# A change to a kernel

A Trainium2 kernel in Tile. Each change is traced through the code before it is run; then its result is given, and at the end why.

## The inputs

From the reference program:

~~~python
D_MODEL = 1024
BATCH = 1
SEQ = 512
DEPTH = 2
N_MIXERS = 2
N_A_LAYERS = (DEPTH + 1) // 2
N_B_LAYERS = DEPTH // 2
HG_EXPAND = 128
HG_HEADS = D_MODEL // HG_EXPAND
HG_KDIM = HG_EXPAND
HG_VDIM = D_MODEL // HG_HEADS
HG_CHUNK = 32
ATT_HEAD_DIM = 128
ATT_HEADS = D_MODEL // ATT_HEAD_DIM
DILATED_GROUPS = ((128, 1), (512, 4), (2048, 16))
N_GROUPS = len(DILATED_GROUPS)
ATT_QKV_COLS = N_GROUPS * 3 * ATT_HEADS * ATT_HEAD_DIM
ROPE_THETA = 500000.0
ROPE_DIM = ATT_HEAD_DIM // 4
D_FF = -(-(8 * D_MODEL) // (3 * 256)) * 256
NORM_EPS = 1e-6
kernel_name = 'hybrid_hgrn2_dilated_attn_block'
_drawn_inputs = setup_inputs
def setup_inputs(seed: int = 0) -> dict:
    key = jax.random.key(seed)
    ks = jax.random.split(key, 16)
    D = D_MODEL
    nrm = jax.random.normal
    x = nrm(ks[0], (BATCH, SEQ, D), jnp.float32)
    c = nrm(ks[1], (BATCH, D), jnp.float32)
    offset = jax.random.randint(ks[2], (BATCH, 1), 0, 1024, dtype=jnp.int32)
    positions = offset + jnp.arange(SEQ, dtype=jnp.int32)[None, :]
    ada_w = nrm(ks[3], (DEPTH, D, 6 * D), jnp.float32) * (0.5 * D ** -0.5)
    ada_b = nrm(ks[4], (DEPTH, 6 * D), jnp.float32) * 0.02
    norm_g = 1.0 + 0.05 * nrm(ks[5], (DEPTH, 4, D), jnp.float32)
    hgrn_w_in = nrm(ks[6], (N_A_LAYERS, D, 4 * D), jnp.float32) * D ** -0.5
    hgrn_lower_bounds = 1.0 + 0.5 * nrm(ks[7], (N_A_LAYERS, D), jnp.float32)
    hgrn_norm_g = 1.0 + 0.05 * nrm(ks[8], (N_A_LAYERS, D), jnp.float32)
    hgrn_w_out = nrm(ks[9], (N_A_LAYERS, D, D), jnp.float32) * D ** -0.5
    attn_w_in = nrm(ks[10], (N_B_LAYERS, D, ATT_QKV_COLS), jnp.float32) * D ** -0.5
    attn_w_out = nrm(ks[11], (N_B_LAYERS, D, D), jnp.float32) * D ** -0.5
    ffn_w_in = nrm(ks[12], (DEPTH, D, 2 * D_FF), jnp.float32) * D ** -0.5
    ffn_w_out = nrm(ks[13], (DEPTH, D_FF, D), jnp.float32) * D_FF ** -0.5
    return {'x': x, 'c': c, 'positions': positions, 'ada_w': ada_w, 'ada_b': ada_b,
            'norm_g': norm_g, 'hgrn_w_in': hgrn_w_in, 'hgrn_lower_bounds': hgrn_lower_bounds,
            'hgrn_norm_g': hgrn_norm_g, 'hgrn_w_out': hgrn_w_out, 'attn_w_in': attn_w_in,
            'attn_w_out': attn_w_out, 'ffn_w_in': ffn_w_in, 'ffn_w_out': ffn_w_out}
def setup_inputs(seed=0):
    import zlib
    import numpy as np
    out = dict(_drawn_inputs(seed))
    spreads = {}
    factors = {}
    for name, (base, spread) in spreads.items():
        noise = np.random.default_rng([zlib.crc32(name.encode()), seed]).standard_normal(out[name].shape)
        drawn = base * np.exp(spread * noise) if base else spread * noise
        out[name] = jnp.asarray(drawn.astype(out[name].dtype))
    for name, factor in factors.items():
        out[name] = (out[name] * factor).astype(out[name].dtype)
    return out
~~~

## The kernel

This version passes the check below. Parts that the changes do not touch are left out, as marked.

~~~python
from contextlib import ExitStack
import numpy as np
import concourse.bass as bass
import concourse.tile as tile
from concourse import mybir
from concourse.masks import make_identity
F32 = mybir.dt.float32
F32R = mybir.dt.float32r
I32 = mybir.dt.int32
AF = mybir.ActivationFunctionType
OP = mybir.AluOpType
AX = mybir.AxisListType
P = 128
S = 512
D = 1024
KT = D // P
NT = S // P
DFF = 2816
NF = DFF // P
NH = 8
EPS = 1e-6
NEG = -1e30
PRIO = 600
SCALE = 128 ** -0.5
TWO_PI = 2.0 * np.pi
C1 = 6.28125
C2 = float(np.float32(int((TWO_PI - C1) * 2 ** 21) / 2 ** 21))
C3 = float(np.float32(TWO_PI - C1 - C2))
MAGIC = 12582912.0
class Stream:
    def __init__(self, nc, pool, items, raws, parts):
        self.nc, self.pool, self.items, self.raws, self.parts = nc, pool, items, raws, parts
        self.loaded = 0
        self.done = 0
        self.raw = {}
        self.ready = []
        self.wpos = [i for i, it in enumerate(items) if it[0] == "w"]
        self.taken = 0
    def _load(self, i):
        kind, src = self.items[i][:2]
        t = self.pool.tile([P, 2048], F32, name=f"raw{i}", tag="raw", bufs=self.raws)
# ... lines 42 to 51 left out
    def load_next(self):
        self._load(self.loaded)
        self.loaded += 1
    def _fill(self):
        while self.loaded < len(self.items) and self.loaded < self.done + self.raws:
            self._load(self.loaded)
            self.loaded += 1
    def process_to(self, end):
        while self.done < end:
            self._fill()
            i = self.done
            kind = self.items[i][0]
            t = self.raw.pop(i)
            if kind == "w":
                hi = self.pool.tile([P, 2048], F32R, name=f"hi{i}", tag="hi", bufs=self.parts)
                lo = self.pool.tile([P, 2048], F32R, name=f"lo{i}", tag="lo", bufs=self.parts)
                n = 4 if self.taken == 0 and not self.ready else 1
                for k in range(n):
                    sl = slice(k * 2048 // n, (k + 1) * 2048 // n)
                    self.nc.scalar.copy(hi[:, sl], t[:, sl])
                    self.nc.vector.tensor_sub(lo[:, sl], t[:, sl], hi[:, sl].bitcast(F32))
                self.ready.append((hi, lo))
            else:
                self.items[i][2](t)
            self.done += 1
        self._fill()
    def take(self, ahead=None):
        ahead = self.parts - 1 if ahead is None else ahead
        k = min(self.taken + ahead, len(self.wpos) - 1)
        self.process_to(self.wpos[k] + 1)
        if k == len(self.wpos) - 1:
            self.process_to(len(self.items))
        self.taken += 1
        return self.ready.pop(0)
class Fillers:
    def __init__(self):
        self.at = {}
        self.n = 0
    def add(self, when, fn):
        self.at.setdefault(max(when, self.n), []).append(fn)
    def tick(self):
        for fn in self.at.pop(self.n, []):
            fn()
        self.n += 1
    def drain(self):
        while self.at:
            self.tick()
def block_kernel(tc, x, c, positions, ada_w, ada_b, norm_g, hgrn_w_in, lower, hgrn_norm_g, hgrn_w_out,
                 attn_w_in, attn_w_out, ffn_w_in, ffn_w_out, inv_freq, out):
    nc = tc.nc
    act, dve, pool, pe = nc.scalar, nc.vector, nc.gpsimd, nc.tensor
    x2, out2 = x[0], out[0]
    V4 = lambda t: t.rearrange("p (a b) -> p a b", a=4)
    with ExitStack() as ctx:
        base = ctx.enter_context(tc.tile_pool(name="base", bufs=1))
        wp = ctx.enter_context(tc.tile_pool(name="weights", bufs=1))
        psum = ctx.enter_context(tc.tile_pool(name="psum", bufs=1, space=bass.MemoryType.PSUM))
        dpool = ctx.enter_context(tc.tile_pool(name="scratch", bufs=1, space=bass.MemoryType.DRAM))
        uid = [0]
        def bank(tag):
            uid[0] += 1
            return psum.tile([P, 512], F32, name=f"ps_{tag}{uid[0]}", tag=tag, bufs={"mm": 4, "a": 2, "b": 2}[tag])
        def fresh(p, shape, tag, bufs=1, dt=F32):
            uid[0] += 1
            return p.tile(shape, dt, name=f"{tag}{uid[0]}", tag=tag, bufs=bufs)
        hx = ctx.enter_context(ExitStack())
        otp = hx.enter_context(tc.tile_pool(name="h_ot", bufs=1))
        pre = ctx.enter_context(ExitStack())
        sp = pre.enter_context(tc.tile_pool(name="start", bufs=1))
        pos_i = sp.tile([32, S], I32, name="pos_i")
        act.dma_start(pos_i, positions.broadcast_to((32, S)))
        invf = sp.tile([32, 1], F32, name="invf")
        act.dma_start(invf, inv_freq)
        rowsB = sp.tile([88, P], F32, name="rowsB")
        act.dma_start(rowsB[80:88, :], c.rearrange("o (k p) -> (o k) p", p=P))
        act.dma_start(rowsB[0:64, :], norm_g.rearrange("l v (k p) -> (l v k) p", p=P))
        act.dma_start(rowsB[64:72, :], hgrn_norm_g.rearrange("o (k p) -> (o k) p", p=P))
        act.dma_start(rowsB[72:80, :], lower.rearrange("o (k p) -> (o k) p", p=P))
        rowsA = sp.tile([96, P], F32, name="rowsA")
        act.dma_start(rowsA, ada_b.rearrange("l (v p) -> (l v) p", p=P))
        h = base.tile([P, NT, D], F32, name="h")
        for t in range(NT):
            nc.sync.dma_start(h[:, t], x2[t * P:(t + 1) * P, :])
        ident = base.tile([P, P], F32, name="ident")
        make_identity(nc, ident)
        ones = base.tile([P, P], F32, name="ones")
        pool.memset(ones, 1.0)
        expo = base.tile([P, 4], F32, name="expo")
        pool.memset(expo, -0.5)
        causal = base.tile([P, P], F32, name="causal")
        pool.affine_select(causal, ones, [[1, P]], OP.is_ge, 0.0, base=0, channel_multiplier=-1)
        epsb = base.tile([P, 1], F32, name="epsb")
        pool.memset(epsb, EPS)
        tb = bank("a")
        pe.transpose(tb[:, 0:88], rowsB, ident[0:88, 0:88])
        smallB = base.tile([P, 88], F32, name="smallB")
        dve.tensor_copy(smallB, tb[:, 0:88])
        ngc = lambda l, v: smallB[:, (l * 4 + v) * 8:(l * 4 + v + 1) * 8]
        hng = smallB[:, 64:72]
        ta = bank("a")
        pe.transpose(ta[:, 0:96], rowsA, ident[0:96, 0:96])
        adab = base.tile([P, 96], F32, name="adab")
        dve.tensor_copy(adab, ta[:, 0:96])
        abc = lambda l, v: adab[:, (l * 6 + v) * 8:(l * 6 + v + 1) * 8]
        cond = base.tile([P, 8], F32, name="cond")
        act.activation(cond, smallB[:, 80:88], AF.Sigmoid)
        dve.tensor_mul(cond, cond, smallB[:, 80:88])
        lbt = sp.tile([P, 4, 8], F32, name="lbt")
        low = smallB[:, 72:80]
        dve.tensor_sub(lbt[:, 0], low, low)
        act.activation(lbt[:, 1], lbt[:, 0], AF.Exp)
        dve.reciprocal(lbt[:, 2], lbt[:, 1])
        dve.tensor_mul(lbt[:, 2], lbt[:, 2], lbt[:, 1])
        lb = base.tile([P, 8], F32, name="lb")
        dve.tensor_sub(lb, lbt[:, 2], lbt[:, 2])
        omlb = base.tile([P, 8], F32, name="omlb")
        dve.tensor_scalar(omlb, lb, -1.0, 1.0, op0=OP.mult, op1=OP.add)
        cs = base.tile([32, 2, S], F32, name="cs")
        sgn = sp.tile([32, 1], F32, name="sgn")
        pool.affine_select(sgn, ones[0:32, 0:1], [[0, 1]], OP.is_ge, -1.0, base=-16, channel_multiplier=1)
        cols = base.tile([P, 8, 8], F32, name="cols")
        accs = {}
        gates = {}
        def ada_chunk(l, v, hf, kq):
            both = (l, v) in ((0, 2), (0, 4), (0, 3), (1, 2))
            def run(raw):
                if kq == 0:
                    accs[l, v, hf] = fresh(base, [P, 512], "acc", 2)
                a = accs[l, v, hf]
                r = V4(raw)
                for k in range(2 if both else 4):
                    kt = kq * 4 + k
                    sc = cond[:, kt:kt + 1]
                    if kt == 0:
                        dve.tensor_scalar(a, r[:, k], sc, None, op0=OP.mult)
                    else:
                        dve.scalar_tensor_tensor(a, r[:, k], sc, a, op0=OP.mult, op1=OP.add)
                if both:
                    for k in (2, 3):
                        pool.tensor_scalar(r[:, k], r[:, k], cond[:, kq * 4 + k:kq * 4 + k + 1], 0.0, op0=OP.mult, op1=OP.add)
                    pool.tensor_add(r[:, 2], r[:, 2], r[:, 3])
                    pool.tensor_add(a, a, r[:, 2])
# ... lines 194 to 196 left out
        def ada_item(l, v, hf, kq):
            src = ada_w[l, kq * 512:(kq + 1) * 512, v * D + hf * 512:v * D + (hf + 1) * 512]
            return ("ada", src.rearrange("(k p) n -> p k n", p=P), ada_chunk(l, v, hf, kq))
        def to_col(dst, rows, k):
            jk = fresh(base, [P, P], "diag", 1)
            dve.tensor_tensor_reduce(jk, rows[:, k * P:(k + 1) * P], ident, 1.0, 0.0, OP.mult, OP.add, dst)
        def col_done(l, v, sl):
            dst = cols[:, l * 4 + v - (1 if v > 2 else 0), sl]
            dve.tensor_add(dst, dst, abc(l, v)[:, sl])
            if v in (1, 4):
                dve.scalar_tensor_tensor(dst, dst, 1.0, ngc(l, 0 if v == 1 else 2)[:, sl], op0=OP.add, op1=OP.mult)
        def col_fin(l, v, hf):
            def run(_=None):
                a = accs.pop((l, v, hf))
                for k in range(4):
                    c = l * 4 + v - (1 if v > 2 else 0)
                    to_col(cols[:, c, hf * 4 + k:hf * 4 + k + 1], a, k)
                col_done(l, v, slice(hf * 4, hf * 4 + 4))
            return run
        def row_fin(l, v, hf):
            def run(raw):
                if hf == 0:
                    gates[l, v] = fresh(base, [P, D], "gate", 1)
                g = gates[l, v][:, hf * 512:(hf + 1) * 512]
                dve.tensor_add(g, accs.pop((l, v, hf)), raw[:, 0:512])
                dve.scalar_tensor_tensor(g, g, 1.0, raw[:, 512:D], op0=OP.add, op1=OP.mult)
            return run
        def fin_item(l, v, hf):
            if v not in (2, 5):
                return ("do", None, col_fin(l, v, hf))
            sl = slice(hf * 512, (hf + 1) * 512)
            b = ada_b[l:l + 1, v * D + hf * 512:v * D + (hf + 1) * 512].broadcast_to((P, 512))
            n = norm_g[l, v // 2 if v == 2 else 3:(2 if v == 2 else 4), sl].broadcast_to((P, 512))
            return ("rows", (b, n), row_fin(l, v, hf))
        def ada_seq(*vecs):
            res, last = [], None
            for l, v in vecs:
                for hf in range(2):
                    res.append([ada_item(l, v, hf, 0)])
                    res.append(([fin_item(*last)] if last else []) + [ada_item(l, v, hf, 1)])
                    last = (l, v, hf)
            return res + [[], [fin_item(*last)]]
        def win(w, c0, n=256):
            return ("w", w[:, c0:c0 + n].rearrange("(k p) n -> p k n", p=P))
        def wtok(w, kq, c0):
            return ("w", w[kq * 512:(kq + 1) * 512, c0:c0 + 512].rearrange("(k p) n -> p k n", p=P))
        def wrow(w, j):
            return ("w", w[j * 256:(j + 1) * 256, :].rearrange("(k p) n -> p k n", p=P))
        def weave(ws, others, first, every=1):
            res, o = [], list(others)
            for i, w in enumerate(ws):
                res.append(w)
                if i >= first and (i - first) % every == 0 and o:
                    res += o.pop(0)
            return res + [i for g in o for i in g]
        items = []
        W = hgrn_w_in[0]
        hg = []
        hg_v = [("w", W[q * 256:(q + 1) * 256, 2 * D:3 * D].rearrange("(k p) n -> p k n", p=P)) for q in range(4)]
        for p in range(4):
            hg += [win(W, D + p * 256), win(W, p * 256)]
        for p in range(4):
            hg.append(win(W, 3 * D + p * 256))
        hg_o = [wtok(hgrn_w_out[0], kq, hf * 512) for hf in range(2) for kq in range(2)]
        def ffn_ws(l):
            a = []
            for j in range(NF // 2):
                a += [win(ffn_w_in[l], j * 256), win(ffn_w_in[l], DFF + j * 256)]
            return a, [wrow(ffn_w_out[l], j) for j in range(NF // 2)]
        items += hg_v + weave(hg, ada_seq((0, 2), (0, 4), (0, 3)), 0)
        items += hg_o
        f0a, f0b = ffn_ws(0)
        items += weave(f0a + f0b[:6], ada_seq((0, 5), (1, 1), (1, 0), (1, 4), (1, 3)), 2) + f0b[6:]
        AW = attn_w_in[0]
        def av(g, hf):
            return [wtok(AW, kq, (g * 3 + 2) * D + hf * 512) for kq in range(2)]
        def aqk(g, hd):
            return ("w", tuple(AW[:, (g * 3 + k) * D + hd * P:(g * 3 + k) * D + (hd + 1) * P].rearrange(
                "(k p) n -> p k n", p=P) for k in range(2)))
        at = []
        order = []
        for hd in range(NH):
# ... lines 279 to 293 left out
        st = Stream(nc, wp, items, 2, 3)
        fl = Fillers()
        uh = base.tile([P, KT, S], F32R, name="uh")
        ul = base.tile([P, KT, S], F32R, name="ul")
        def split(hi, lo, src):
            act.copy(hi, src)
            dve.tensor_sub(lo, src, hi.bitcast(F32))
        def three(ps, ah, al, bh, bl, start, stop):
            pe.matmul(ps, ah, bh, start=start, stop=False)
            pe.matmul(ps, ah, bl, start=False, stop=False)
            pe.matmul(ps, al, bh, start=False, stop=stop)
        def block(whi, wlo, c0, width, ps=None, tok=slice(0, S)):
            ps = bank("mm") if ps is None else ps
            for kt in range(KT):
                a = kt * width + c0
                three(ps[:, tok], whi[:, a:a + P], wlo[:, a:a + P], uh[:, kt, tok], ul[:, kt, tok], kt == 0, kt == KT - 1)
            return ps
        def rstd_of(dst, ss, n, pl, k):
            v = fresh(pl, [P, k], "rv", 2)
            dve.tensor_scalar(v, ss, 1.0 / n, EPS, op0=OP.mult, op1=OP.add)
            pool.tensor_tensor(dst, v, expo[:, 0:k], op=OP.pow)
        def norm_rows(pl, t):
            xn = fresh(pl, [P, D], "xn", 2)
            ss = fresh(pl, [P, 1], "ss", 2)
            act.activation(xn, h[:, t], AF.Square, accum_out=ss)
            r = fresh(pl, [P, 1], "rr", 2)
            rstd_of(r, ss, D, pl, 1)
            dve.tensor_scalar(xn, h[:, t], r, None, op0=OP.mult)
            return xn
        def to_u(pl, t, xn, l, which):
            A = cols[:, l * 4 + (1 if which == 0 else 3)]
            B = cols[:, l * 4 + (0 if which == 0 else 2)]
            u = fresh(pl, [P, KT, P], "u", 1)
            tok = slice(t * P, (t + 1) * P)
            for q in range(2):
# ... lines 329 to 341 left out
                pool.tensor_sub(ul[:, q4, tok], u[:, q4], uh[:, q4, tok].bitcast(F32))
        def add_back(pl, t, ys, gate):
            ss = fresh(pl, [P, 2], "ss2", 2)
            yg = fresh(pl, [P, D], "yg", 2)
# ... lines 346 to 353 left out
            dve.scalar_tensor_tensor(h[:, t], yg, r, h[:, t], op0=OP.mult, op1=OP.add)
        def finish(pl, t, ys, gate, nxt):
            add_back(pl, t, ys, gate)
            if nxt is None:
                nc.sync.dma_start(out2[t * P:(t + 1) * P, :], h[:, t])
                return None
            return norm_rows(pl, t)
        late = []
        def end_turns():
            while late:
                late.pop(0)()
            turns.close()
        turns = ctx.enter_context(ExitStack())
        def tail(side, mm, gate, nxt):
            xns = {}
            uid[0] += 1
            pl = turns.enter_context(tc.tile_pool(name=f"turn{uid[0]}", bufs=1, side=side))
            def turn(t):
                to_u(pl, t, xns.pop(t), *nxt)
            for t in range(NT):
                ys, rest = mm(t)
                if nxt and t >= 2:
                    turn(t - 2)
                rest()
                with tc.high_priority(offset=PRIO):
                    xns[t] = finish(pl, t, ys, gate, nxt)
            if nxt:
                late.extend([lambda: turn(2), lambda: turn(3)])
        def mixer_out(oT, core, main, side, gate, nxt):
            aux = ExitStack()
            uid[0] += 1
            roll = aux.enter_context(tc.tile_pool(name=f"roll{uid[0]}", bufs=1, side=bass.opposite_side(side)))
            y0 = [bank("mm") for _ in range(NT)]
            for kq in range(2):
                whi, wlo = st.take()
                for k in range(4):
                    kt = kq * 4 + k
                    oh, ol = fresh(roll, [P, S], "oh", 2, F32R), fresh(roll, [P, S], "ol", 2, F32R)
                    split(oh, ol, oT[:, kt])
                    for t in range(NT):
                        tok = slice(t * P, (t + 1) * P)
                        w = slice(k * 512, (k + 1) * 512)
                        three(y0[t], oh[:, tok], ol[:, tok], whi[:, w], wlo[:, w], kt == 0, kt == 7)
                    fl.tick()
                if kq == 0:
                    fl.drain()
            core.close()
            pl = aux.enter_context(tc.tile_pool(name=f"wide{uid[0]}", bufs=1, side=bass.opposite_side(side)))
            oh = pl.tile([P, KT, S], F32R, name=f"ohall{uid[0]}")
            ol = pl.tile([P, KT, S], F32R, name=f"olall{uid[0]}")
            for kt in range(KT):
                split(oh[:, kt], ol[:, kt], oT[:, kt])
            main.close()
            ws = [st.take(), st.take(1)]
            def mm(t):
                y1 = bank("a" if t % 2 == 0 else "b")
                tok = slice(t * P, (t + 1) * P)
                def some(kts):
                    for kt in kts:
                        whi, wlo = ws[kt // 4]
                        w = slice((kt % 4) * 512, (kt % 4 + 1) * 512)
                        three(y1, oh[:, kt, tok], ol[:, kt, tok], whi[:, w], wlo[:, w], kt == 0, kt == 7)
                some(range(3))
                return [y0[t], y1], lambda: some(range(3, 8))
            tail(side, mm, gate, nxt)
            aux.close()
        def ffn(l, nxt, side):
            with ExitStack() as fx:
                mx = fx.enter_context(ExitStack())
                mp = mx.enter_context(tc.tile_pool(name=f"mid{l}", bufs=1, side=side))
                midt = mp.tile([P, NF, S], F32, name=f"mid{l}")
                mid = lambda f: midt[:, f]
                with tc.tile_pool(name=f"sg{l}", bufs=1, side=side) as sgp:
                    for j in range(NF // 2):
                        if j == 0:
                            ws = [st.take(), st.take(1)]
                            pss = [bank("mm") for _ in range(4)]
                            for th in range(2):
                                for i in range(4):
                                    if i in (1, 3) and th == 0:
                                        late.pop(0)()
                                    block(*ws[i // 2], (i % 2) * P, 256, pss[i], slice(th * 256, (th + 1) * 256))
                            end_turns()
                        else:
                            pss = []
                            for i in range(2):
                                w = st.take()
                                pss += [block(*w, k * P, 256) for k in range(2)]
                        for k in range(2):
                            sg = fresh(sgp, [P, S], "sg", 4)
                            act.activation(sg, pss[k], AF.Silu)
                            dve.tensor_mul(mid(2 * j + k), pss[2 + k], sg)
                fl.drain()
                roll = fx.enter_context(tc.tile_pool(name=f"roll{l}", bufs=1, side=bass.opposite_side(side)))
                y0 = [bank("mm") for _ in range(NT)]
                y1 = [bank("a"), bank("b"), bank("a"), bank("b")]
                parts = {}
                def part(f):
                    oh, ol = fresh(roll, [P, S], "oh", 5, F32R), fresh(roll, [P, S], "ol", 5, F32R)
                    split(oh, ol, mid(f))
                    parts[f] = (oh, ol)
                NJ = NF // 2
                part(0)
                part(1)
                def prods(t, f, w, k):
                    oh, ol = parts[f]
                    tok = slice(t * P, (t + 1) * P)
                    for n, y in ((0, y0[t]), (1, y1[t])):
                        a = slice(k * D + n * 512, k * D + (n + 1) * 512)
                        three(y, oh[:, tok], ol[:, tok], w[0][:, a], w[1][:, a], f == 0, f == NF - 1)
# ... lines 464 to 474 left out
                def mm(t):
                    def some(ks):
                        for k in ks:
                            prods(t, NF - 4 + k, ws[k // 2], k % 2)
                    some(range(2))
                    return [y0[t], y1[t]], lambda: some(range(2, 4))
                tail(side, mm, gates.pop((l, 5)), nxt)
        first = {}
        for q in range(4):
            for v in (1, 0):
                t = fresh(sp, [P, 2048], "first", 4)
                src = ada_w[0, :, v * D + q * 256:v * D + (q + 1) * 256]
                nc.sync.dma_start(t.rearrange("p (a b) -> p a b", a=KT), src.rearrange("(k p) n -> p k n", p=P))
                first[v, q] = t
            if q < 2:
                st.load_next()
        a0 = sp.tile([32, S], F32, name="a0")
        a1 = sp.tile([32, S], F32, name="a1")
        dve.tensor_copy(a0, pos_i)
        dve.tensor_scalar(a0, a0, invf, None, op0=OP.mult)
        dve.tensor_scalar(a1, a0, float(np.float32(1.0 / TWO_PI)), MAGIC, op0=OP.mult, op1=OP.add)
        dve.tensor_scalar(a1, a1, MAGIC, None, op0=OP.subtract)
        for cc in (C1, C2, C3):
            dve.scalar_tensor_tensor(a0, a1, -cc, a0, op0=OP.mult, op1=OP.add)
        dve.tensor_scalar(a0, a0, float(np.float32(3.1415925)), -float(np.float32(3.1415925)), op0=OP.min, op1=OP.max)
        act.activation(cs[:, 1], a0, AF.Sin)
        act.activation(a1, a0, AF.Sin, scale=0.5)
        dve.tensor_mul(a1, a1, a1)
        dve.tensor_scalar(cs[:, 0], a1, -2.0, 1.0, op0=OP.mult, op1=OP.add)
        dve.tensor_scalar(cs[:, 1], cs[:, 1], sgn, None, op0=OP.mult)
        xnT = otp.tile([P, KT, S], F32, name="xnT", tag="oT")
        for t in range(NT):
            xn = norm_rows(sp, t)
            for q in range(2):
                b = bank("a" if q == 0 else "b")
                for k in range(4):
                    pe.transpose(b[:, k * P:(k + 1) * P], xn[:, (q * 4 + k) * P:(q * 4 + k + 1) * P], ident)
                act.copy(xnT[:, q * 4:q * 4 + 4, t * P:(t + 1) * P], V4(b))
        vbanks = [[bank("mm") for _ in range(4)], [bank("a"), bank("a"), bank("b"), None]]
        vw = []
        def v_prod(ps, t, hf, kt, w):
            tok = slice(t * P, (t + 1) * P)
            c0 = (kt % 2) * D + hf * 512
            three(ps, uh[:, kt, tok], ul[:, kt, tok], w[0][:, c0:c0 + 512], w[1][:, c0:c0 + 512], kt == 0, kt == KT - 1)
        for q in range(4):
            sums = bank("b")
            for n, v in enumerate((1, 0)):
                r = first[v, q].rearrange("p (a b) -> p a b", a=KT)
                acc = fresh(sp, [P, 256], "facc", 2)
                for kt in range(KT):
                    if kt == 0:
                        dve.tensor_scalar(acc, r[:, kt], cond[:, kt:kt + 1], None, op0=OP.mult)
                    else:
                        dve.scalar_tensor_tensor(acc, r[:, kt], cond[:, kt:kt + 1], acc, op0=OP.mult, op1=OP.add)
                for j in range(2):
                    pe.matmul(sums[:, n * 2 + j:n * 2 + j + 1], acc[:, j * P:(j + 1) * P], ones[:, 0:1],
                              start=True, stop=True)
                sl = slice(2 * q, 2 * q + 2)
                dve.tensor_copy(cols[:, v, sl], sums[:, n * 2:n * 2 + 2])
                col_done(0, v, sl)
            for kt in (2 * q, 2 * q + 1):
                act.activation(uh[:, kt], xnT[:, kt], AF.Identity, bias=cols[:, 0, kt:kt + 1], scale=cols[:, 1, kt:kt + 1])
                dve.tensor_scalar(xnT[:, kt], xnT[:, kt], cols[:, 1, kt:kt + 1], cols[:, 0, kt:kt + 1],
                                  op0=OP.mult, op1=OP.add)
                dve.tensor_sub(ul[:, kt], xnT[:, kt], uh[:, kt].bitcast(F32))
            vw.append(st.take(1 if q < 3 else 0))
            for kt in (2 * q, 2 * q + 1):
                for hf in range(2):
                    for t in range(NT):
                        if vbanks[hf][t] is not None:
                            v_prod(vbanks[hf][t], t, hf, kt, vw[q])
        pre.close()
        oT = otp.tile([P, NH, S], F32, name="oT_h", tag="oT")
        cx = hx.enter_context(ExitStack())
        vp = cx.enter_context(tc.tile_pool(name="h_v", bufs=1))
        cp = cx.enter_context(tc.tile_pool(name="h_core", bufs=1))
        v_tok = vp.tile([P, NT, D], F32, name="v_tok")
        head = vp.tile([P, S], F32, name="head")
        pool.memset(head, 0.0)
        def tok_proj(dst, c0, view, ticks=()):
            ws = [st.take(), st.take(1)]
            for t in range(NT):
                ps = bank("mm")
                for kt in range(KT):
                    if kt == 4 and late:
                        late.pop(0)()
                    whi, wlo = ws[kt // 4]
                    w = slice((kt % 4) * 512, (kt % 4 + 1) * 512)
                    three(ps, view(uh[:, kt])[t], view(ul[:, kt])[t], whi[:, w], wlo[:, w], kt == 0, kt == KT - 1)
                act.copy(dst[:, t, c0:c0 + 512], ps)
                if t in ticks:
                    fl.tick()
        nat = lambda a: [a[:, t * P:(t + 1) * P] for t in range(NT)]
        res = lambda a: [a.rearrange("p (l r) -> p r l", r=4)[:, t] for t in range(NT)]
        for hf in range(2):
            for t in range(NT):
                if vbanks[hf][t] is None:
                    vbanks[hf][t] = bank("b")
                    for kt in range(KT):
                        v_prod(vbanks[hf][t], t, hf, kt, vw[kt // 2])
                act.copy(v_tok[:, t, hf * 512:(hf + 1) * 512], vbanks[hf][t])
        C16 = lambda a: a.rearrange("p (c t) -> p c t", t=32)
        B44 = lambda a: a.rearrange("p (b c t) -> p b c t", b=4, c=4)
        def head_prep(hd, T, K, Q):
            g = {}
            dve.tensor_scalar(T, T, omlb[:, hd:hd + 1], lb[:, hd:hd + 1], op0=OP.mult, op1=OP.add)
            dve.tensor_scalar(K, K, omlb[:, hd:hd + 1], None, op0=OP.mult)
            dve.tensor_copy(C16(head)[:, :, 0:1], C16(T)[:, :, 0:1])
            dve.tensor_scalar(C16(T)[:, :, 0:1], C16(T)[:, :, 0:1], 0.0, None, op0=OP.mult)
            bb = fresh(cp, [P, S], "bb", 1)
            dve.tensor_tensor_scan(bb, T, head, 0.0, op0=OP.mult, op1=OP.add)
            dec = fresh(cp, [P, 16], "dec", 2)
            dve.tensor_copy(dec, C16(bb)[:, :, 31])
            qd = fresh(cp, [P, S], "qd", 2)
            ki = fresh(cp, [P, S], "ki", 2)
            ke = T
            dve.reciprocal(ki, bb)
            dve.tensor_mul(ki, ki, K)
            dve.tensor_mul(qd, bb, Q)
            dve.tensor_tensor(C16(ke), C16(ki), dec.unsqueeze(2).broadcast_to((P, 16, 32)), op=OP.mult)
            d4 = dec.rearrange("p (b c) -> p b c", c=4)
            f = fresh(cp, [P, 4, 4], "fpre", 2)
            s = fresh(cp, [P, 4, 4], "fsuf", 2)
            tot = fresh(cp, [P, 4, 1], "ftot", 2)
            f64 = fresh(cp, [P, 4, 4], "f64", 2)
            dve.tensor_copy(f[:, :, 0:1], ones[:, 0:4].unsqueeze(2))
            dve.tensor_copy(f[:, :, 1:2], d4[:, :, 0:1])
            dve.tensor_mul(f[:, :, 2:3], d4[:, :, 0:1], d4[:, :, 1:2])
            dve.tensor_mul(f[:, :, 3:4], f[:, :, 2:3], d4[:, :, 2:3])
            dve.tensor_copy(s[:, :, 3:4], ones[:, 0:4].unsqueeze(2))
            dve.tensor_copy(s[:, :, 2:3], d4[:, :, 3:4])
            dve.tensor_mul(s[:, :, 1:2], d4[:, :, 2:3], d4[:, :, 3:4])
            dve.tensor_mul(s[:, :, 0:1], s[:, :, 1:2], d4[:, :, 1:2])
            dve.tensor_mul(tot, s[:, :, 0:1], d4[:, :, 0:1])
            dve.tensor_copy(f64, ones[:, 0:16].rearrange("p (b c) -> p b c", c=4))
            dve.tensor_copy(f64[:, :, 0:1], d4[:, :, 1:2])
            dve.tensor_copy(f64[:, :, 3:4], d4[:, :, 2:3])
            bc = lambda a: a.unsqueeze(3).broadcast_to((P, 4, a.shape[2], 32))
            q128 = fresh(cp, [P, S], "q128", 2)
            k128 = fresh(cp, [P, S], "k128", 2)
            m64 = fresh(cp, [P, S], "m64", 2)
            pool.tensor_tensor(B44(k128), B44(ke), bc(s), op=OP.mult)
            dve.tensor_tensor(B44(m64)[:, :, 0:2], B44(ke)[:, :, 0:2], bc(f64[:, :, 0:2]), op=OP.mult)
            dve.tensor_tensor(B44(m64)[:, :, 2:4], B44(qd)[:, :, 2:4], bc(f64[:, :, 2:4]), op=OP.mult)
            pool.tensor_tensor(B44(q128), B44(qd), bc(f), op=OP.mult)
            g.update(qd=qd, ki=ki, ke=ke, q128=q128, k128=k128, m64=m64, tot=tot, hd=hd)
            return g
        def core_a(g):
            a = bank("a")
            for b in range(NT):
                o = b * P
                qd, ki, ke, m64 = g["qd"], g["ki"], g["ke"], g["m64"]
                pe.matmul(a[:, o:o + P], ki[:, o:o + P], qd[:, o:o + P], start=True, stop=True)
                for s in (0, 64):
                    pe.matmul(a[s:s + 32, o + s + 32:o + s + 64], ke[:, o + s:o + s + 32],
                              qd[:, o + s + 32:o + s + 64], start=True, stop=True, tile_position=(0, s))
                pe.matmul(a[0:64, o + 64:o + P], m64[:, o:o + 64], m64[:, o + 64:o + P], start=True, stop=True,
                          tile_position=(0, 0))
            aT = fresh(cp, [P, NT, P], "aT", 2)
            dve.tensor_tensor(aT, V4(a), causal.unsqueeze(1).broadcast_to((P, NT, P)), op=OP.mult)
            g["aT"] = aT
            kb = bank("a")
            for b in range(NT - 1):
                pe.transpose(kb[:, b * P:(b + 1) * P], g["k128"][:, b * P:(b + 1) * P], ident)
            act.copy(g["k128"][:, 0:384], kb[:, 0:384])
        def core_b(g):
            hs = slice(g["hd"] * P, (g["hd"] + 1) * P)
            kv = bank("b")
            for b in range(NT - 1):
                pe.matmul(kv[:, b * P:(b + 1) * P], g["k128"][:, b * P:(b + 1) * P], v_tok[:, b, hs], start=True, stop=True)
            sts = fresh(cp, [P, 3, P], "state", 1)
            dve.tensor_copy(sts[:, 0], kv[:, 0:P])
            for b in (1, 2):
                dve.scalar_tensor_tensor(sts[:, b], sts[:, b - 1], g["tot"][:, b], kv[:, b * P:(b + 1) * P],
                                         op0=OP.mult, op1=OP.add)
            g["sts"] = sts
        def core_c(g):
            hd = g["hd"]
            hs = slice(hd * P, (hd + 1) * P)
            ob = bank("b")
            for b in range(NT):
                sl = slice(b * P, (b + 1) * P)
                pe.matmul(ob[:, sl], g["aT"][:, b], v_tok[:, b, hs], start=True, stop=b == 0)
                if b:
                    pe.matmul(ob[:, sl], g["q128"][:, sl], g["sts"][:, b - 1], start=False, stop=True)
            on = fresh(cp, [P, NT, P], "aT", 2).rearrange("p a b -> p (a b)")
            act.activation(on, ob, AF.Square)
            ss = fresh(cp, [P, 4], "oss", 2)
            dve.tensor_reduce(ss, V4(on), axis=AX.X, op=OP.add)
            r = fresh(cp, [P, 4], "orr", 2)
            rstd_of(r, ss, P, cp, 4)
            dve.tensor_tensor(V4(on), V4(ob), r.unsqueeze(2).broadcast_to((P, 4, P)), op=OP.mult)
            g["on"] = on
        def core_d(g):
            hd = g["hd"]
            tb = bank("a")
            for b in range(NT):
                pe.transpose(tb[:, b * P:(b + 1) * P], g["on"][:, b * P:(b + 1) * P], ident)
            act.activation(oT[:, hd], tb, AF.Copy, scale=hng[:, hd:hd + 1])
        fl.n = 0
        for p in range(4):
            tiles = []
            whi, wlo = st.take()
            for k in range(2):
                ps = block(whi, wlo, k * P, 256)
                T = fresh(cp, [P, S], "T", 4)
                K = fresh(cp, [P, S], "K", 2)
                act.activation(T, ps, AF.Sigmoid)
                act.activation(K, ps, AF.Sigmoid, scale=-1.0)
                tiles.append([T, K])
                fl.tick()
            whi, wlo = st.take()
            for k in range(2):
                ps = block(whi, wlo, k * P, 256)
                Q = fresh(cp, [P, S], "Q", 2)
                act.activation(Q, ps, AF.Sigmoid)
                dve.tensor_mul(Q, Q, ps)
                tiles[k].append(Q)
                if k == 1:
                    for i in range(2):
                        n = fl.n + i
                        g = {}
                        fl.add(n, lambda g=g, a=(2 * p + i, *tiles[i]): g.update(head_prep(*a)))
                        fl.add(n + 2, lambda g=g: core_a(g))
                        fl.add(n + 3, lambda g=g: core_b(g))
                        fl.add(n + 4, lambda g=g: core_c(g))
                        fl.add(n + 5, lambda g=g: core_d(g))
                fl.tick()
        for p in range(4):
            whi, wlo = st.take()
            for k in range(2):
                hd = 2 * p + k
                ps = block(whi, wlo, k * P, 256)
                sg = fresh(cp, [P, S], "Q", 2)
                act.activation(sg, ps, AF.Sigmoid)
                dve.tensor_mul(sg, sg, ps)
                fl.tick()
                dve.tensor_mul(oT[:, hd], oT[:, hd], sg)
        fl.drain()
        cx.close()
        mixer_out(oT, cx, hx, "left", gates.pop((0, 2)), (0, 1))
        ffn(0, (1, 0), "right")
        hx = ctx.enter_context(ExitStack())
        otp = hx.enter_context(tc.tile_pool(name="a_ot", bufs=1))
        oT = otp.tile([P, NH, S], F32, name="oT_a")
        cx = hx.enter_context(ExitStack())
        mk = cx.enter_context(tc.tile_pool(name="a_mk", bufs=1))
        maskN = mk.tile([P, 256], F32, name="maskN")
        maskR = mk.tile([P, 256], F32, name="maskR")
        tmpx = ExitStack()
        mt = tmpx.enter_context(tc.tile_pool(name="a_masks", bufs=1))
        zero = mt.tile([P, P], F32, name="zero")
        pool.memset(zero, 0.0)
        pool.affine_select(maskN[:, 0:P], zero, [[1, P]], OP.is_ge, NEG, base=0, channel_multiplier=-1)
        for m in (maskN, maskR):
            sl = slice(P, 256) if m is maskN else slice(0, P)
            pool.affine_select(m[:, sl], zero, [[-1, P]], OP.is_ge, NEG, base=0, channel_multiplier=1)
        lq = mt.tile([P, P], I32, name="lq")
        pool.iota(lq, [[1, P]], base=P, channel_multiplier=-1)
        dve.tensor_scalar(lq, lq, 3, None, op0=OP.bitwise_and)
        lqf = mt.tile([P, P], F32, name="lqf")
# ... lines 736 to 739 left out
        vp = cx.enter_context(tc.tile_pool(name="a_v", bufs=1))
        V = [vp.tile([P, NT, 512], F32, name=f"V{g}", tag=f"V{g}") for g in range(3)]
        L4 = lambda a: a.rearrange("p (l r) -> p r l", r=4)
        scr = dpool.tile([NH, 2, S, 2], F32, name="scr")
# ... lines 744 to 746 left out
        ap = cx.enter_context(tc.tile_pool(name="a_core", bufs=1))
        def qk_evac(ps, g, k):
            tl = fresh(ap, [P, S], "qk", 6)
            if g == 0:
# ... lines 751 to 814 left out
        def weights_of(own, other):
            M = fresh(ap, [P, NT], "wM", 2)
# ... lines 817 to 848 left out
        def flips_r(hd):
            st_ = heads[hd]
            st_["p1"] = flip(st_["PR"], range(4), 0)
            st_["p2"] = flip(st_["PR"], range(4), 1)
        def flips_n(hd):
            st_ = heads[hd]
            st_["p0"] = flip(st_["PN"], range(1, 4), 0)
            st_["pn"] = flip(st_["PN"], range(4), 1)
# ... lines 857 to 875 left out
        fl.n = 0
# ... lines 877 to 899 left out
_INS = ['x', 'c', 'positions', 'ada_w', 'ada_b', 'norm_g', 'hgrn_w_in', 'hgrn_lower_bounds', 'hgrn_norm_g',
        'hgrn_w_out', 'attn_w_in', 'attn_w_out', 'ffn_w_in', 'ffn_w_out']
TC_ARGS = dict(schedule_with_timeline_sim=True)
_OUTS = [((1, S, D), 'float32')]
def _inv_freq():
    f = (500000.0 ** (-np.arange(0, 32, 2, dtype=np.float64) / 32)).astype(np.float32)
    return np.concatenate([f, f]).reshape(32, 1)
def kernel(**inputs):
# ... lines 908 to 915 left out
    for name, a in arrays.items():
        args.append(nc.dram_tensor(name, a.shape, mybir.dt.from_np(a.dtype), kind="ExternalInput").ap())
    for i, (shape, dtype) in enumerate(_OUTS):
        args.append(nc.dram_tensor(f"out_{i}_dram", shape, mybir.dt.from_np(np.dtype(dtype)), kind="ExternalOutput").ap())
# ... lines 920 to 924 left out
~~~

## The check

Each version is built for the chip and then run in the instruction-level simulator with its race detector on. The run must end, and the outputs must be finite and agree with the reference within bounds. A version can fail by a data race, a semaphore race, a deadlock, NaN or inf, wrong values, a read of memory that it has not written, or a refusal by the build. The simulator fills memory that was never written with NaN and refuses most reads of bytes that still belong to an earlier tile. Tile gives a tile its slot at its first write; tiles of one tag take their slots in the order in which the code first writes them, while other ready work may be reordered; a deadlock over slots is found when the kernel is built. The race detector takes semaphore waits and drains, with what follows from them, as order. Queue order serves between TensorE's matmuls and transposes, except in the row-tile case below; on another engine it does not order a compute instruction's write after an earlier compute instruction's read, whatever the distance. It also counts as data races, when nothing orders them, two engines on one PSUM bank and 32-partition quadrant, reads included; two matmuls from different row tiles of one tiling mode into one bank and quadrant; and two Pool instructions in which different Q7 cores both read or both write the same 16 partitions, the cores being counted from each operand's start partition. A wait on an engine's compute instruction covers its earlier compute instructions. Most reads of SBUF or PSUM bytes last written under another tensor's name are refused, padding included.

## Change 1, to the kernel above

~~~diff
--- before.py
+++ after.py
@@ -69,7 +69,8 @@
                 for k in range(n):
                     sl = slice(k * 2048 // n, (k + 1) * 2048 // n)
                     self.nc.scalar.copy(hi[:, sl], t[:, sl])
-                    self.nc.vector.tensor_sub(lo[:, sl], t[:, sl], hi[:, sl].bitcast(F32))
+                    sub = self.nc.gpsimd if len(self.items[i]) > 2 else self.nc.vector
+                    sub.tensor_sub(lo[:, sl], t[:, sl], hi[:, sl].bitcast(F32))
                 self.ready.append((hi, lo))
             else:
                 self.items[i][2](t)
@@ -118,16 +119,12 @@
         otp = hx.enter_context(tc.tile_pool(name="h_ot", bufs=1))
         pre = ctx.enter_context(ExitStack())
         sp = pre.enter_context(tc.tile_pool(name="start", bufs=1))
-        pos_i = sp.tile([32, S], I32, name="pos_i")
-        act.dma_start(pos_i, positions.broadcast_to((32, S)))
-        invf = sp.tile([32, 1], F32, name="invf")
-        act.dma_start(invf, inv_freq)
         rowsB = sp.tile([88, P], F32, name="rowsB")
+        rowsA = sp.tile([96, P], F32, name="rowsA")
         act.dma_start(rowsB[80:88, :], c.rearrange("o (k p) -> (o k) p", p=P))
         act.dma_start(rowsB[0:64, :], norm_g.rearrange("l v (k p) -> (l v k) p", p=P))
         act.dma_start(rowsB[64:72, :], hgrn_norm_g.rearrange("o (k p) -> (o k) p", p=P))
         act.dma_start(rowsB[72:80, :], lower.rearrange("o (k p) -> (o k) p", p=P))
-        rowsA = sp.tile([96, P], F32, name="rowsA")
         act.dma_start(rowsA, ada_b.rearrange("l (v p) -> (l v) p", p=P))
         h = base.tile([P, NT, D], F32, name="h")
         for t in range(NT):
@@ -156,19 +153,7 @@
         cond = base.tile([P, 8], F32, name="cond")
         act.activation(cond, smallB[:, 80:88], AF.Sigmoid)
         dve.tensor_mul(cond, cond, smallB[:, 80:88])
-        lbt = sp.tile([P, 4, 8], F32, name="lbt")
-        low = smallB[:, 72:80]
-        dve.tensor_sub(lbt[:, 0], low, low)
-        act.activation(lbt[:, 1], lbt[:, 0], AF.Exp)
-        dve.reciprocal(lbt[:, 2], lbt[:, 1])
-        dve.tensor_mul(lbt[:, 2], lbt[:, 2], lbt[:, 1])
-        lb = base.tile([P, 8], F32, name="lb")
-        dve.tensor_sub(lb, lbt[:, 2], lbt[:, 2])
-        omlb = base.tile([P, 8], F32, name="omlb")
-        dve.tensor_scalar(omlb, lb, -1.0, 1.0, op0=OP.mult, op1=OP.add)
         cs = base.tile([32, 2, S], F32, name="cs")
-        sgn = sp.tile([32, 1], F32, name="sgn")
-        pool.affine_select(sgn, ones[0:32, 0:1], [[0, 1]], OP.is_ge, -1.0, base=-16, channel_multiplier=1)
         cols = base.tile([P, 8, 8], F32, name="cols")
         accs = {}
         gates = {}
@@ -252,11 +237,12 @@
         items = []
         W = hgrn_w_in[0]
         hg = []
-        hg_v = [("w", W[q * 256:(q + 1) * 256, 2 * D:3 * D].rearrange("(k p) n -> p k n", p=P)) for q in range(4)]
+        hg_v = [("w", W[q * 256:(q + 1) * 256, 2 * D:3 * D].rearrange("(k p) n -> p k n", p=P)) + (() if q == 0 else (0,)) for q in range(4)]
         for p in range(4):
             hg += [win(W, D + p * 256), win(W, p * 256)]
-        for p in range(4):
-            hg.append(win(W, 3 * D + p * 256))
+            if p:
+                hg.append(win(W, 3 * D + (p - 1) * 256))
+        hg.append(win(W, 3 * D + 3 * 256))
         hg_o = [wtok(hgrn_w_out[0], kq, hf * 512) for hf in range(2) for kq in range(2)]
         def ffn_ws(l):
             a = []
@@ -417,6 +403,27 @@
                 return [y0[t], y1], lambda: some(range(3, 8))
             tail(side, mm, gate, nxt)
             aux.close()
+        def rotary(pl):
+            pos_i = pl.tile([32, S], I32, name="pos_i")
+            invf = pl.tile([32, 1], F32, name="invf")
+            sgn = pl.tile([32, 1], F32, name="sgn")
+            pool.affine_select(sgn, ones[0:32, 0:1], [[0, 1]], OP.is_ge, -1.0, base=-16, channel_multiplier=1)
+            act.dma_start(pos_i, positions.broadcast_to((32, S)))
+            act.dma_start(invf, inv_freq)
+            a0 = pl.tile([32, S], F32, name="a0")
+            a1 = pl.tile([32, S], F32, name="a1")
+            dve.tensor_copy(a0, pos_i)
+            dve.tensor_scalar(a0, a0, invf, None, op0=OP.mult)
+            dve.tensor_scalar(a1, a0, float(np.float32(1.0 / TWO_PI)), MAGIC, op0=OP.mult, op1=OP.add)
+            dve.tensor_scalar(a1, a1, MAGIC, None, op0=OP.subtract)
+            for cc in (C1, C2, C3):
+                dve.scalar_tensor_tensor(a0, a1, -cc, a0, op0=OP.mult, op1=OP.add)
+            dve.tensor_scalar(a0, a0, float(np.float32(3.1415925)), -float(np.float32(3.1415925)), op0=OP.min, op1=OP.max)
+            act.activation(cs[:, 1], a0, AF.Sin)
+            act.activation(a1, a0, AF.Sin, scale=0.5)
+            dve.tensor_mul(a1, a1, a1)
+            dve.tensor_scalar(cs[:, 0], a1, -2.0, 1.0, op0=OP.mult, op1=OP.add)
+            dve.tensor_scalar(cs[:, 1], cs[:, 1], sgn, None, op0=OP.mult)
         def ffn(l, nxt, side):
             with ExitStack() as fx:
                 mx = fx.enter_context(ExitStack())
@@ -425,6 +432,8 @@
                 mid = lambda f: midt[:, f]
                 with tc.tile_pool(name=f"sg{l}", bufs=1, side=side) as sgp:
                     for j in range(NF // 2):
+                        if j == 2 and l == 0:
+                            rotary(sgp)
                         if j == 0:
                             ws = [st.take(), st.take(1)]
                             pss = [bank("mm") for _ in range(4)]
@@ -488,20 +497,6 @@
                 first[v, q] = t
             if q < 2:
                 st.load_next()
-        a0 = sp.tile([32, S], F32, name="a0")
-        a1 = sp.tile([32, S], F32, name="a1")
-        dve.tensor_copy(a0, pos_i)
-        dve.tensor_scalar(a0, a0, invf, None, op0=OP.mult)
-        dve.tensor_scalar(a1, a0, float(np.float32(1.0 / TWO_PI)), MAGIC, op0=OP.mult, op1=OP.add)
-        dve.tensor_scalar(a1, a1, MAGIC, None, op0=OP.subtract)
-        for cc in (C1, C2, C3):
-            dve.scalar_tensor_tensor(a0, a1, -cc, a0, op0=OP.mult, op1=OP.add)
-        dve.tensor_scalar(a0, a0, float(np.float32(3.1415925)), -float(np.float32(3.1415925)), op0=OP.min, op1=OP.max)
-        act.activation(cs[:, 1], a0, AF.Sin)
-        act.activation(a1, a0, AF.Sin, scale=0.5)
-        dve.tensor_mul(a1, a1, a1)
-        dve.tensor_scalar(cs[:, 0], a1, -2.0, 1.0, op0=OP.mult, op1=OP.add)
-        dve.tensor_scalar(cs[:, 1], cs[:, 1], sgn, None, op0=OP.mult)
         xnT = otp.tile([P, KT, S], F32, name="xnT", tag="oT")
         for t in range(NT):
             xn = norm_rows(sp, t)
@@ -516,7 +511,7 @@
             tok = slice(t * P, (t + 1) * P)
             c0 = (kt % 2) * D + hf * 512
             three(ps, uh[:, kt, tok], ul[:, kt, tok], w[0][:, c0:c0 + 512], w[1][:, c0:c0 + 512], kt == 0, kt == KT - 1)
-        for q in range(4):
+        def quarter(q):
             sums = bank("b")
             for n, v in enumerate((1, 0)):
                 r = first[v, q].rearrange("p (a b) -> p a b", a=KT)
@@ -536,13 +531,29 @@
                 act.activation(uh[:, kt], xnT[:, kt], AF.Identity, bias=cols[:, 0, kt:kt + 1], scale=cols[:, 1, kt:kt + 1])
                 dve.tensor_scalar(xnT[:, kt], xnT[:, kt], cols[:, 1, kt:kt + 1], cols[:, 0, kt:kt + 1],
                                   op0=OP.mult, op1=OP.add)
-                dve.tensor_sub(ul[:, kt], xnT[:, kt], uh[:, kt].bitcast(F32))
-            vw.append(st.take(1 if q < 3 else 0))
+                (dve if q == 0 else pool).tensor_sub(ul[:, kt], xnT[:, kt], uh[:, kt].bitcast(F32))
+        vw.append(st.take(1))
+        quarter(0)
+        for q in range(4):
             for kt in (2 * q, 2 * q + 1):
                 for hf in range(2):
                     for t in range(NT):
                         if vbanks[hf][t] is not None:
                             v_prod(vbanks[hf][t], t, hf, kt, vw[q])
+                if kt % 2 == 0 and q < 3:
+                    quarter(q + 1)
+            if q < 3:
+                vw.append(st.take(1 if q < 2 else 0))
+        lbt = sp.tile([P, 4, 8], F32, name="lbt")
+        low = smallB[:, 72:80]
+        dve.tensor_sub(lbt[:, 0], low, low)
+        tc.keep_in_program_order(act.activation(lbt[:, 1], lbt[:, 0], AF.Exp))
+        dve.reciprocal(lbt[:, 2], lbt[:, 1])
+        dve.tensor_mul(lbt[:, 2], lbt[:, 2], lbt[:, 1])
+        lb = base.tile([P, 8], F32, name="lb")
+        dve.tensor_sub(lb, lbt[:, 2], lbt[:, 2])
+        omlb = base.tile([P, 8], F32, name="omlb")
+        dve.tensor_scalar(omlb, lb, -1.0, 1.0, op0=OP.mult, op1=OP.add)
         pre.close()
         oT = otp.tile([P, NH, S], F32, name="oT_h", tag="oT")
         cx = hx.enter_context(ExitStack())
@@ -577,8 +588,8 @@
         B44 = lambda a: a.rearrange("p (b c t) -> p b c t", b=4, c=4)
         def head_prep(hd, T, K, Q):
             g = {}
-            dve.tensor_scalar(T, T, omlb[:, hd:hd + 1], lb[:, hd:hd + 1], op0=OP.mult, op1=OP.add)
-            dve.tensor_scalar(K, K, omlb[:, hd:hd + 1], None, op0=OP.mult)
+            act.activation(T, T, AF.Identity, scale=omlb[:, hd:hd + 1], bias=lb[:, hd:hd + 1])
+            act.activation(K, K, AF.Copy, scale=omlb[:, hd:hd + 1])
             dve.tensor_copy(C16(head)[:, :, 0:1], C16(T)[:, :, 0:1])
             dve.tensor_scalar(C16(T)[:, :, 0:1], C16(T)[:, :, 0:1], 0.0, None, op0=OP.mult)
             bb = fresh(cp, [P, S], "bb", 1)
@@ -658,9 +669,9 @@
                 if b:
                     pe.matmul(ob[:, sl], g["q128"][:, sl], g["sts"][:, b - 1], start=False, stop=True)
             on = fresh(cp, [P, NT, P], "aT", 2).rearrange("p a b -> p (a b)")
-            act.activation(on, ob, AF.Square)
             ss = fresh(cp, [P, 4], "oss", 2)
-            dve.tensor_reduce(ss, V4(on), axis=AX.X, op=OP.add)
+            for b in range(NT):
+                act.activation(V4(on)[:, b], V4(ob)[:, b], AF.Square, accum_out=ss[:, b:b + 1])
             r = fresh(cp, [P, 4], "orr", 2)
             rstd_of(r, ss, P, cp, 4)
             dve.tensor_tensor(V4(on), V4(ob), r.unsqueeze(2).broadcast_to((P, 4, P)), op=OP.mult)
@@ -671,13 +682,26 @@
             for b in range(NT):
                 pe.transpose(tb[:, b * P:(b + 1) * P], g["on"][:, b * P:(b + 1) * P], ident)
             act.activation(oT[:, hd], tb, AF.Copy, scale=hng[:, hd:hd + 1])
+        def gate_pair(p):
+            whi, wlo = st.take()
+            for k in range(2):
+                ps = block(whi, wlo, k * P, 256)
+                sg = fresh(vp, [P, S], "Q", 2)
+                act.activation(sg, ps, AF.Sigmoid)
+                dve.tensor_mul(sg, sg, ps)
+                fl.add(fl.n + (2 if p < 3 else 4),
+                       lambda hd=2 * p + k, sg=sg: dve.tensor_mul(oT[:, hd], oT[:, hd], sg))
+                fl.tick()
+            if p == 3:
+                fl.drain()
+        LAG = 2
         fl.n = 0
         for p in range(4):
             tiles = []
             whi, wlo = st.take()
             for k in range(2):
                 ps = block(whi, wlo, k * P, 256)
-                T = fresh(cp, [P, S], "T", 4)
+                T = fresh(cp, [P, S], "T", 3)
                 K = fresh(cp, [P, S], "K", 2)
                 act.activation(T, ps, AF.Sigmoid)
                 act.activation(K, ps, AF.Sigmoid, scale=-1.0)
@@ -686,7 +710,7 @@
             whi, wlo = st.take()
             for k in range(2):
                 ps = block(whi, wlo, k * P, 256)
-                Q = fresh(cp, [P, S], "Q", 2)
+                Q = fresh(vp, [P, S], "Q", 2)
                 act.activation(Q, ps, AF.Sigmoid)
                 dve.tensor_mul(Q, Q, ps)
                 tiles[k].append(Q)
@@ -695,22 +719,14 @@
                         n = fl.n + i
                         g = {}
                         fl.add(n, lambda g=g, a=(2 * p + i, *tiles[i]): g.update(head_prep(*a)))
-                        fl.add(n + 2, lambda g=g: core_a(g))
-                        fl.add(n + 3, lambda g=g: core_b(g))
-                        fl.add(n + 4, lambda g=g: core_c(g))
-                        fl.add(n + 5, lambda g=g: core_d(g))
+                        fl.add(n + LAG, lambda g=g: core_a(g))
+                        fl.add(n + LAG + 1, lambda g=g: core_b(g))
+                        fl.add(n + LAG + 2, lambda g=g: core_c(g))
+                        fl.add(n + LAG + 3, lambda g=g: core_d(g))
                 fl.tick()
-        for p in range(4):
-            whi, wlo = st.take()
-            for k in range(2):
-                hd = 2 * p + k
-                ps = block(whi, wlo, k * P, 256)
-                sg = fresh(cp, [P, S], "Q", 2)
-                act.activation(sg, ps, AF.Sigmoid)
-                dve.tensor_mul(sg, sg, ps)
-                fl.tick()
-                dve.tensor_mul(oT[:, hd], oT[:, hd], sg)
-        fl.drain()
+            if p:
+                gate_pair(p - 1)
+        gate_pair(3)
         cx.close()
         mixer_out(oT, cx, hx, "left", gates.pop((0, 2)), (0, 1))
         ffn(0, (1, 0), "right")
~~~

### Trace

1. Hunks.
- `process_to`: `lo` subtraction goes to Pool for "w" items longer than 2.
- Start: `pos_i`, `invf`, `sgn` and the `lbt`/`lb`/`omlb` chain removed here.
- `hg_v` q=1..3 get a third field. `hg` is reordered.
- `rotary(sgp)` at `j == 2`, `l == 0` adds `pos_i`, `invf`, `sgn`, `a0`, `a1` and writes `cs`.
- `quarter(q)` is interleaved with `v_prod`, takes move, and `ul` for q>0 goes to Pool. Tags "b", "hi", "lo".
- The `lb` chain is traced before `pre.close()`, with `keep_in_program_order`.
- `head_prep`: T and K scaling on ScalarE. `core_c`: four `Square` with `accum_out`.
- `gate_pair` is interleaved. "T" goes from 4 to 3 slots. "Q" moves to `vp`, shared by `Q` and `sg`, 2 slots.

2. Weight order. `hg` is f0,q0, f1,q1,g0, f2,q2,g1, f3,q3,g2, g3, still 12 items. The loop takes f, q, then `gate_pair(p - 1)` for p≥1, then `gate_pair(3)`. The sequences match item for item. `_load` reads `self.items[i][:2]`; its remainder and the end of `ada_chunk` are left out.

3. Pool operands. `lo`, `t`, `hi`, `ul`, `xnT`, `uh` are all SBUF, 128 partitions from partition 0. Each Q7 core keeps its own 16 partitions, so the cross-core hazard of the Trainium skill page "GPSIMD Engine Reference" cannot arise. `sgn` and `ones[0:32, 0:1]` also start at 0. A Pool write into F32R already builds in `pool.tensor_sub(ul[:, q4, tok], ...)`. No PSUM operand reaches Pool.

4. Start takes. `take(1)` splits w0 and w1, the next w2, the next w3, and `take(0)` nothing new.
Can `hi3`, the fourth tile in 3 slots, get a slot? `hi0` is last read by `v_prod(vbanks[hf][t], t, hf, kt, vw[kt // 2])` for the late bank [1][3], kt 0 and 1.
That bank needs a "b" slot. The first-write order is sums0, `vbanks[1][2]`, sums1, sums2, sums3, late bank. `vbanks[1][2]` holds one slot and the sums rotate through the other.
sums3 is freed by the `tensor_copy` into `cols`, which depends on `first`, `cond` and `ones`, not on `hi3`. The chain sums3 → late bank kt 0,1 → `hi3` → kt 6,7 has no cycle.
`quarter(q + 1)` writes `uh`/`ul` for kt 2q+2 and 2q+3 after kt 2q, ahead of their reads in trip q+1. `vw[q+1]` is appended before that trip.

5. `lb` chain. It reads `smallB[:, 72:80]`, written at the start, and `lb`/`omlb` are first read in `head_prep`. If `Exp` is held behind earlier ScalarE work, the latest such work is the `hi3` copy, whose chain in step 4 involves neither `Exp` nor `v_tok`. The Trainium skill does not say what `keep_in_program_order` does, so nothing is inferred from it.

6. Ticks.
- p=0: ticks 0 to 3. prep0/1 at 3/4, `core_a` 5/6, b 6/7, c 7/8, d 8/9.
- p=1: ticks 4 to 7. prep2/3 at 7/8, a 9/10, d 12/13. `gate_pair(0)` ticks 8 and 9, mul0 at 10, mul1 at 11.
- p=2: ticks 10 to 13. prep4/5 at 13/14, a 15/16, d 18/19. `gate_pair(1)` gives mul2 at 16, mul3 at 17.
- p=3: ticks 16 to 19. prep6/7 at 19/20, a 21/22, d 24/25. `gate_pair(2)` gives mul4 at 22, mul5 at 23.
- `gate_pair(3)`: n=22 gives mul6 at 26, n=23 gives mul7 at 27.
Is `oT[:, hd]` written by `core_d` before its multiply? The pairs are 8<10, 9<11, 12<16, 13<17, 18<22, 19<23, 24<26, 25<27. `fl.drain()` runs through 27 before `cx.close()`.

7. Tag "T", 3 slots. `ke = T` is last read in `core_a`. T2 takes the third slot. T3 is written just before tick 5 and needs T0's slot, freed by `core_a(0)` at tick 5.
Is that a cycle? The `core_a(0)` matmuls need `ki`, `qd`, `ke`, `m64` from prep0 (tick 3) and an "a" bank, both freed by the `v_tok` copies. None of these depends on T3, so the matmuls are ready work that can move ahead.
T4 takes T1's slot (tick 6), T5 T2's (9), T6 T3's (10) and T7 T4's (15), each freed earlier in the code.

8. Tag "Q", 2 slots. The write order is Q0,Q1,Q2,Q3,sg0,sg1,Q4,Q5,sg2,sg3,Q6,Q7,sg4,sg5,sg6,sg7.
sg0 follows prep2 (7), sg1 prep3 (8), Q4 mul0 (10), Q5 mul1 (11), sg2 prep4 (13), sg3 prep5 (14), Q6 mul2 (16), Q7 mul3 (17), sg4 prep6 (19), sg5 prep7 (20).
sg6 is written before tick 22, where mul4 frees sg4, and sg7 before tick 23, where mul5 frees sg5. mul4 needs only sg4 and `core_d(4)` from tick 18, mul5 only sg5 and tick 19. Both can run first, and the slots come free.

9. ScalarE replacements. `Identity` computes T·`omlb`+`lb` and `Copy` computes K·`omlb`, the same formulas with [P,1] SBUF pointers; `Copy` carries a scale only.
The four `Square` calls each sum 128 columns of `ob` into `ss[:, b:b + 1]`, filling all 4 columns. VectorE's read of `ob` needs `r`, which needs all of `ss`, so it follows the last ScalarE read of that bank. The removed `tensor_reduce` carried no other ordering.

10. `rotary`. The arithmetic is the removed block line for line, and every tile is written under its own name before it is read. `cs` lives in `base`. It is written in `ffn(0, ...)`, and the attention code comes after; `qk_evac` is partly left out.

11. Space in `ffn(0)`, bytes per partition, small tiles padded to 32. The `turn` pool is still open when `sgp` opens, so both are counted.
- `base`: h 16384, ident/ones/causal/diag 2048, expo/epsb/cond/lb/omlb 160, smallB 352, adab 384, cs 4096, cols 256, acc 4096, gate 4096, uh+ul 32768, total 64640.
- `wp`: 8 × 8192 = 65536. `midt`: 45056.
- `sgp`: 8192 + 6144 + 64 = 14400.
- `turn`: yg 8192, xn 8192, u 4096, ss2/ss/rr/rv 256, total 20736.
The sum is 210368. The Trainium skill page "SBUF — State Buffer" gives about 208 KiB usable, which leaves about 2,400 bytes. Tiles in the left-out lines of `add_back` and `to_u` are not counted. The mixer phase shrinks by 2048 with "T", and the start phase by about 6 KiB.

12. Weighing. No printed line gives a certain fault. The three slot inversions (T3, sg6, sg7) resolve through independent ready work, and every gate multiply follows its `core_d`. The possible faults, in order, are a build refusal over the margin of about 2,400 bytes in `ffn(0)` or over `keep_in_program_order`, then a slot deadlock. The riskiest new access is the deferred `dve.tensor_mul(oT[:, hd], oT[:, hd], sg)`, closed by `fl.n + (2 if p < 3 else 4)`, which puts heads 6 and 7 at ticks 26 and 27, after 24 and 25. The version is expected to pass.

Verdict before the run: it passes the check (chance of passing: 69 in 100).

### Result

The version passed the check.

## Why change 1 passed

A near version read memory that it had not written, or went out of bounds:

~~~text
RuntimeError: Attempt to read data for sbuf tensor oT_h_564 (id: 71) accessed memory that's potentially conflicting with
  - xnT_132 (line 500, 
~~~

From that version to this one:

~~~diff
--- before.py
+++ after.py
@@ -684,5 +684,4 @@
             act.activation(oT[:, hd], tb, AF.Copy, scale=hng[:, hd:hd + 1])
         def gate_pair(p):
-            sgs = []
             whi, wlo = st.take()
             for k in range(2):
@@ -691,13 +690,10 @@
                 act.activation(sg, ps, AF.Sigmoid)
                 dve.tensor_mul(sg, sg, ps)
-                if p < 3:
-                    dve.tensor_mul(oT[:, 2 * p + k], oT[:, 2 * p + k], sg)
-                sgs.append(sg)
+                fl.add(fl.n + (2 if p < 3 else 4),
+                       lambda hd=2 * p + k, sg=sg: dve.tensor_mul(oT[:, hd], oT[:, hd], sg))
                 fl.tick()
             if p == 3:
                 fl.drain()
-                for k in range(2):
-                    dve.tensor_mul(oT[:, 2 * p + k], oT[:, 2 * p + k], sgs[k])
-        LAG = 3
+        LAG = 2
         fl.n = 0
         for p in range(4):
~~~

`oT` and `xnT` share the tag "oT" in a one-slot pool, so `oT[:, hd]` holds `xnT` bytes until `core_d` writes it. The rule is the check's, and the message reports a case of it: most reads of bytes last written under another tile's name are refused. The order comes from the code: `core_d` must be traced before the gate multiply.

In the earlier passing kernel the gate loop began at tick 16, and each multiply came after its `core_d`. This change moves `gate_pair(0)` up to ticks 8 and 9. `fl.add(fl.n + (2 if p < 3 else 4), ...)` defers the multiplies to ticks 10, 11, 16, 17, 22, 23, 26, 27, after `core_d` at 8, 9, 12, 13, 18, 19, 24, 25.

The near version multiplied at once under `if p < 3:`, with `LAG = 3`. Head 0's multiply was traced before tick 8 and its `core_d` at tick 9; head 1's before tick 9 against tick 10. The message names `oT_h_564` against `xnT_132` but no instruction. In the printed code only the multiplies of heads 0 and 1 read a slice of `oT` ahead of its `core_d`, and the message does not say which of the two was refused. `LAG = 2` alone would put `core_d(0)` at tick 8, still after that multiply (not run), so the deferral is what closes the fault. The pass is the simulator's; a chip run is not run.

The trace in hindsight. The forecast was right. Step 6 decided it with "8<10, 9<11"; its ticks recount correctly. Step 12 named the right line but cited heads 6 and 7, while the near version's exposed heads were 0 and 1.

Step 5: "the latest such work is the `hi3` copy" is false in code order; the activations of `quarter(3)` into `uh` for kt 6 and 7 are traced later. Step 12: "three slot inversions" undercounts; `hi3` of step 4 is another.

Steps 2, 10 and 11 rested partly on left-out lines (`_load`, `qk_evac`, `add_back`, `to_u`); the sum 210368 recounts. The result settles that the space fits, `keep_in_program_order` builds and no slot deadlock arises.

To carry over. When a consumer is moved earlier among steps deferred through `fl.add`, number the ticks and confirm for every head, the first included, that the write of its slice is traced before the read. A tile that shares a one-slot tag with an earlier one holds that tile's bytes until then.
